# A change to a kernel

A Trainium2 kernel in raw Bass. Each change is traced through the code before it is run; then its result is given, and at the end why.

## The inputs

From the reference program:

~~~python
D_MODEL = 1024
BATCH = 1
SEQ = 1024
DEPTH = 1
DEC_BATCH = 8
DEC_SEQ = 4
PAST_LEN = 512
PAGE_SIZE = 128
N_BRANCH = 4
BRANCH_W = D_MODEL // 4
H_A = 4
HD_A = BRANCH_W // H_A
Q_BLOCK = 128
SB_BIAS_INIT = -8.0
H_B = 4
DK_B = BRANCH_W // H_B
DV_B = BRANCH_W // H_B
CHUNK_B = 64
W_C = BRANCH_W
H_C = 4
CONV_C = 4
RG_C = 8.0
W_D = BRANCH_W
POOL_WINDOWS = (2, 4, 8, 16)
POOL_G = len(POOL_WINDOWS)
POOL_HIST = max(POOL_WINDOWS) - 1
D_FF = 2816
CONV_F = 3
D_PLE = 256
EPS = 1e-6
IN_SIZES = (BRANCH_W,) * 10 + (N_BRANCH * D_MODEL,)
F32 = jnp.float32
kernel_name = 'hybrid_sb_hgrn2_rglru_pool_decoder_step'
~~~

The reference program's inputs, by name, type and shape:

~~~text
x_prompt: float32 [1, 1024, 1024]
x_sample: float32 [8, 4, 1024]
cache_k: float32 [1, 40, 128, 4, 64]
cache_v: float32 [1, 40, 128, 4, 64]
state_hgrn: float32 [1, 8, 4, 64, 64]
state_rglru_h: float32 [1, 8, 256]
state_rglru_conv: float32 [1, 8, 3, 256]
state_pool: float32 [1, 8, 15, 256]
state_ffn_conv: float32 [1, 8, 2, 5632]
page_table: int32 [8, 4]
p_prompt: float32 [1, 1, 1024, 256]
p_sample: float32 [1, 8, 4, 256]
norm_mix: float32 [1, 1024]
w_in: float32 [1, 1024, 6656]
q_norm: float32 [1, 64]
k_norm: float32 [1, 64]
sb_bias: float32 [1, 4]
lb_logits: float32 [1, 256]
hgrn_norm: float32 [1, 64]
conv_c_w: float32 [1, 4, 256]
conv_c_b: float32 [1, 256]
w_rg_a: float32 [1, 4, 64, 64]
b_rg_a: float32 [1, 256]
w_rg_x: float32 [1, 4, 64, 64]
b_rg_x: float32 [1, 256]
lam: float32 [1, 256]
w_pool: float32 [1, 4, 64, 64]
pool_scale: float32 [1, 256]
w_branch: float32 [1, 4, 256, 1024]
w_out: float32 [1, 1024, 1024]
norm_ffn: float32 [1, 1024]
w_up: float32 [1, 1024, 5632]
conv_f_w: float32 [1, 3, 5632]
conv_f_b: float32 [1, 5632]
w_down: float32 [1, 2816, 1024]
norm_ple: float32 [1, 1024]
w_ple_gate: float32 [1, 1024, 1024]
w_ple: float32 [1, 256, 1024]
~~~

## The kernel

This version passes the check below. Parts that the changes do not touch are left out, as marked.

~~~python
from contextlib import ExitStack
import numpy as np
import concourse.bass as bass
from concourse import mybir
F32 = mybir.dt.float32
F32R = mybir.dt.float32r
I32 = mybir.dt.int32
ALU = mybir.AluOpType
ACT = mybir.ActivationFunctionType
ds = bass.ds
P = 128
D = 1024
SEQ = 1024
DB, DL = 8, 4
NS = DB * DL
T = SEQ + NS
KD = D // P
# ... lines 18 to 21 left out
PAST = PAGES * P
# ... lines 23 to 27 left out
CH = 128
NCH = SEQ // CH
# ... lines 30 to 33 left out
XD, GC, GB, QA = range(8, 16, 2)
# ... lines 35 to 45 left out
LEVELS = (64, 32, 16, 8, 4, 2, 1)
NL = len(LEVELS) + 1
# ... lines 48 to 53 left out
PAR, NPAR = table(("norm_mix", KD), ("norm_ffn", KD), ("norm_ple", KD), ("conv_c_w", 8), ("conv_c_b", 2),
                  ("b_rg_a", 2), ("b_rg_x", 2), ("lam", 2), ("pool_scale", 2), ("q_norm", 1), ("k_norm", 1),
# ... lines 56 to 72 left out
SPLITS = ZB + FILLS
MLO, ULO = SPLITS, SPLITS + 4 * LATE
PLACES = (("states0", 2), ("levels0", 8), ("out0", 3), ("start1", 4), ("states1", 2), ("levels1", 8), ("out1", 2),
          ("norms", 6), ("steps", 13))
# ... lines 77 to 87 stand in the diff
def item_of(n):
    return n if n < SAMPLE_ITEM else n + 1
TURNS = [0]
for s_ in range(ITEMS):
# ... lines 92 to 94 left out
def parts(place):
    first = 0
    for name, n in PLACES:
        if name == place:
            return range(first, first + n)
        first += n
    assert False, place
assert sum(n for _, n in PLACES) == 3 * FILLS
USERS = ("XC0", "XC1", "XD0", "XD1", "GC0", "GC1", "C00", "C01", "FB0", "FB1", "D0", "D1", "QB0", "QB1", "C10", "C11",
         "IB0", "IB1", "GB0", "GB1", "VA0", "VA1")
RING = ("XD0", "XD1", "GC0", "GC1", "FB0", "FB1", "QB0", "QB1", "IB0", "IB1", "GB0", "GB1", "VA0", "VA1")
# ... lines 106 to 133 left out
def program(nc, a, o):
    with ExitStack() as ctx:
# ... lines 136 to 138 left out
        def S(name):
            if name not in sems:
                sems[name] = ctx.enter_context(nc.semaphore(name))
            return sems[name]
# ... lines 143 to 147 left out
        small = sb("small", [P, 96])
# ... lines 149 to 151 left out
        BIG = sb("BIG", [P, 16 * T + NR])
# ... lines 153 to 155 left out
        Z = BIG[:, 0:16 * T].rearrange("p (c t) -> p c t", c=16)
        R0 = 16 * T
        ps = [ctx.enter_context(nc.psum_tensor(f"ps{s}", [P, 1536], F32)) for s in range(2)]
        pst = [ctx.enter_context(nc.psum_tensor(f"pst{s}", [P, 512], F32)) for s in range(2)]
# ... lines 160 to 165 left out
        def pc(name, j=0, n=1):
            return par[:, PAR[name] + j:PAR[name] + j + n]
# ... lines 168 to 186 left out
        xs = Region().take(KD, T)
# ... lines 188 to 190 left out
        SS, SQ, RS = Z[:, XD + 1, :], Z[:, GC:GC + 2, :], Z[:, QA, :]
# ... lines 192 to 206 left out
        FB = r.take(2, T)
        QB = r.take(2, T)
        XC = FB
# ... lines 210 to 213 left out
        Sall = r.take(NCH, P)
# ... lines 215 to 218 left out
        KF, QF = Z[:, GC:GC + 2, :], Z[:, QA:QA + 2, :]
# ... lines 220 to 244 left out
        MIX = r.take(KD, T)
# ... lines 246 to 256 left out
        ACC = Region(r.at - R0 + 4 * KD * P).take(T)
        Hh, Hl = rounded("Hh", -8 * T, KD, T), rounded("Hl", 0, KD, T)
# ... lines 259 to 290 left out
        def slab(s):
            return ps[s].rearrange("p (g t) -> p g t", g=3)[:, :, 0:SPAN]
        def spans(x):
            return (x.rearrange("p o (g t) -> p (o g) t", g=3) if len(x.shape) == 3 else
                    x.rearrange("p (g t) -> p g t", g=3))
# ... lines 296 to 303 left out
        def _(sp):
# ... lines 305 to 309 left out
            for k in range(KD):
                if k < len(ZW_PIECES):
                    z_weights(k)
                sp.dma_start(xs[:, k, :], a["x"][k]).then_inc(S(f"x_in{X_SEMS[k]}"), 16)
# ... lines 314 to 330 left out
            def out(name, src, idx=None):
                nonlocal outs
                dst = o[name] if idx is None else o[name][idx]
                sp.dma_start(dst, src).then_inc(S("stored"), 16)
                outs += 16
            def z_wait(user):
                sp.wait_ge(S(f"z_free{USERS.index(user) % 2}"), USERS.index(user) // 2 + 1)
            sp.wait_ge(S("xc_done"), 2)
# ... lines 339 to 341 left out
            sp.wait_ge(S("xc_done"), 4)
# ... lines 343 to 352 left out
            sp.dma_start(spill[0], Z[:, XD:XD + 2, :]).then_inc(S("d_rows"), 16)
            sp.wait_ge(S("c_scanned"), 2)
            sp.wait_ge(S("c_out"), 2)
            sp.dma_start(spill[1], Z[:, GC:GC + 2, :]).then_inc(S("c_rows"), 16)
# ... lines 357 to 377 left out
            sp.dma_start(Z[:, KA:KA + 2, :], gates[0:2].rearrange("n p t -> p n t")).then_inc(S("zk_in0"), 16)
            sp.dma_start(Z[:, QA:QA + 2, :], gates[2:4].rearrange("n p t -> p n t")).then_inc(S("zk_in1"), 16)
            sp.wait_ge(S("pt_in"), 16)
            def page_in(n):
                src, dst = ("ck", kp) if n < DB else ("cv", vp)
# ... lines 383 to 415 left out
            sp.dma_start(Z[:, XD:XD + 2, :], spill[0]).then_inc(S("d_rows"), 16)
            sp.wait_ge(S("page_used"), 2 * DB)
            sp.dma_start(Z[:, GC:GC + 2, :], spill[1]).then_inc(S("c_rows"), 16)
# ... lines 419 to 505 left out
        def _(pe):
# ... lines 507 to 517 left out
            def fill(p, halves=(0, 1)):
                u, part = divmod(p, 3)
                if 0 in halves:
                    if part == 0:
                        pe.wait_ge(S("w_lo"), ZB + u + 1)
                    if fill_before(p):
                        pe.wait_ge(S("gate_out"), fill_before(p))
# ... lines 525 to 549 left out
            for k in range(KD):
                if k in (0, 2, 4):
                    pe.wait_ge(S("zw_lo"), k // 2 + 1)
                pe.wait_ge(S("h_hi"), k + 1)
# ... lines 554 to 558 left out
                pe.wait_ge(S("h_lo"), k + 1)
# ... lines 560 to 573 left out
            def slot_of(user):
                n = USERS.index(user)
                pe.wait_ge(S(f"z_free{n % 2}"), n // 2)
                return n % 2
            def block_z(user):
                r = RING.index(user)
                pe.wait_ge(S("w_lo"), r + 1)
                w = (gate_u[:, 0], gate_u[:, 1]) if user == "GC0" else (Uh[:, r % 2], Ul[:, r % 2])
                dense3(slot_of(user), w, (chunks(Hh), chunks(Hl)), KD, ("h_lo", KD) if user == "GC0" else None)\
                    .then_inc(S("z_done"), 1)
            def unit(user, w, x, ready):
                pe.wait_ge(S("cd_ready"), ready)
                whole(slot_of(user), w, x).then_inc(S("cd_done"), 1)
            def turned_v(n, x):
                for g in range(3):
                    m = 3 * n + g
                    if m >= 2:
                        pe.wait_ge(S("vt_free"), m - 1)
                    for c in range(4 * g, min(4 * g + 4, NCH + 1)):
                        w = P if c < NCH else NS
                        ins = nc.tensor.transpose(pst[m % 2][0:w, (c % 4) * P:(c % 4) * P + P], x[:, c * P:c * P + w],
# ... lines 595 to 601 stand in the diff
                        slot_of(("XD0", "XD1")[s])
                        pe.wait_ge(S("w_lo"), s + 1)
                    for w, x in ((Uh, Hh), (Uh, Hl), (Ul, Hh)):
                        for g, (t0, n) in enumerate(SPANS):
                            ins = nc.tensor.matmul(psb(3 * s + g), w[:, s, k], x[:, k, t0:t0 + n],
                                                   start=(k == 0 and w is Uh and x is Hh),
                                                   stop=(k == KD - 1 and w is Ul))
                    if k == KD - 1:
                        ins.then_inc(S("z_done"), 1)
# ... lines 611 to 618 left out
            block_z("FB1")
            for i in range(2):
                unit(f"D{i}", wpool[:, i], Z[:, XD + i], 3 + i)
# ... lines 622 to 627 left out
            pe.wait_ge(S("z_free0"), USERS.index("IB0") // 2 + 1)
            turned_v(0, turn[:, 0])
            block_z("GB0")
            pe.wait_ge(S("z_free1"), USERS.index("IB1") // 2 + 1)
# ... lines 632 to 635 left out
            for i in range(2):
                pe.wait_ge(S(f"z_free{i}"), USERS.index(f"VA{i}") // 2 + 1)
                turned_v(2 + i, turn[:, i])
            pe.wait_ge(S("vt_free"), 12)
            for i in range(2):
# ... lines 641 to 696 left out
                pe.wait_ge(S("b_afree"), 4 * NL * (i + 1))
# ... lines 698 to 719 left out
                pe.wait_ge(S("gate_out"), parts(f"out{i}")[-1] + 1)
# ... lines 721 to 725 left out
            for j in range(4):
                if j == 0:
                    pe.wait_ge(S("gate_out"), parts("norms")[-2] + 1)
# ... lines 729 to 761 left out
            def transposes(s):
# ... lines 763 to 765 left out
                for g in range(TURNS[s], TURNS[s + 1]):
                    if g >= 2:
                        pe.wait_ge(S("a_tfree"), g - 1)
                    elif g == 0:
                        pe.wait_ge(S("gate_out"), parts("norms")[-1] + 1)
# ... lines 771 to 792 left out
            def filler_free(s):
                done = [f for f in FILL_STEPS if f < s]
                if done:
                    pe.wait_ge(S("gate_out"), parts("steps")[len(done) - 1] + 1)
# ... lines 797 to 1035 left out
        def _(act):
            link = Link(act, S("act_chain"))
            def rstd(src, dst):
                link(nc.scalar.activation(spans(dst), src, ACT.Ln, bias=epsc))
                return nc.scalar.activation(dst, dst, ACT.Exp, scale=-0.5)
            epsc = small[:, 90:91]
            def z_high(p):
                k0, k1 = ZW_PIECES[p]
                act.wait_ge(S(("zk_in0", "zk_in1", "zw_in")[p]), 16)
                nc.scalar.activation(zh[:, :, k0:k1], zw[:, :, k0:k1], ACT.Copy).then_inc(S("zw_hi"), 1)
            act.preload_act_table_set("natural_log_exp_and_others")
            act.wait_ge(S("lam_steps"), 1)
            act.wait_ge(S("params_in"), 16)
            for k in range(KD):
# ... lines 1050 to 1052 left out
                nc.scalar.activation(Hh[:, k], xs[:, k, :], ACT.Copy, scale=pc("norm_mix", k)).then_inc(S("h_hi"), 1)
                if k >= 2:
                    act.wait_ge(S("n1_ss"), k - 1)
                nc.scalar.activation(SQ[:, k % 2], xs[:, k, :], ACT.Square).then_inc(S("n1_sq"), 1)
# ... lines 1057 to 1069 stand in the diff
                    act.wait_ge(S("zc_done"), 3 + k)
# ... lines 1071 to 1080 stand in the diff
                if i:
                    act.wait_ge(S("c_scanned"), i)
                for g, (dst, bias) in enumerate(((cR, "b_rg_a"), (cI, "b_rg_x"))):
                    act.wait_ge(S("cd_done"), (1, 5)[i] + g)
                    nc.scalar.activation(spans(dst), slab(g), ACT.Sigmoid, bias=pc(bias, i)).then_inc(S(f"z_free{g}"), 1)
                for g in range(2):
                    z_wait(f"C{i}{g}")
            def decay(i):
                link(nc.scalar.activation(cA, cR, ACT.Exp, scale=small[:, 20 + i:21 + i]))
                nc.scalar.activation(cB, cA, ACT.Square).then_inc(S("c_a"), 1)
                nc.scalar.activation(cR, cR, ACT.Tanh, scale=small[:, 22 + i:23 + i]).then_inc(S("c_a"), 1)
# ... lines 1092 to 1094 left out
            def gelu(i):
                z_wait(f"GC{i}")
                nc.scalar.activation(Z[:, GC + i, :], Z[:, GC + i, :], ACT.Gelu_apprx_tanh).then_inc(S("c_gelu"), 1)
            def turned_v(n):
                for g in range(3):
                    m = 3 * n + g
                    act.wait_ge(S("vt_done"), m + 1)
                    j, t0, nt, w = (n + 2) % 4, 4 * g, (4, 4, 1)[g], (P, P, NS)[g]
                    nc.scalar.activation(VT[0:w, t0:t0 + nt, j * P:j * P + P],
# ... lines 1104 to 1119 stand in the diff
                nc.scalar.activation(spans(Z[:, XD + i, :]), slab(i), ACT.Copy, scale=pc("pool_scale", i))\
                    .then_inc(S(f"z_free{i}"), 1)
            for i in range(2):
                z_out(f"QB{i}", QB[:, i])
            rates(1)
            decay(1)
            z_out("IB0", turn[:, 0])
            root(1)
            gelu(1)
            z_out("IB1", turn[:, 1])
            act.wait_ge(S("pool_read"), 2)
            turned_v(0)
            z_out("GB0", Z[:, GB, :])
            turned_v(1)
            z_out("GB1", Z[:, GB + 1, :])
            def gate_out(p):
                act.wait_ge(S("gate_done"), p + 1)
                if p >= 2:
                    act.wait_ge(S(f"gate_stored{p % 2}"), 16 * (p // 2))
                nc.scalar.activation(gstage[:, p % 2], psb(fill_bank(p)), ACT.Copy).then_inc(S("gate_out"), 1)
                act.wait_ge(S("gate_out"), p + 1)
                act.dma_start(gates[p // 3, :, (p % 3) * PART:(p % 3) * PART + PART], gstage[:, p % 2])\
                    .then_inc(S(f"gate_stored{p % 2}"), 16)
            def before(i):
                f, q, g = FB[:, i], QB[:, i], Z[:, GB + i, :]
                if i == 0:
                    act.wait_ge(S("d_rows"), 16)
                    for user in ("FB0", "QB0", "GB0"):
                        z_wait(user)
                    for user in ("FB1", "QB1", "GB1"):
                        z_wait(user)
# ... lines 1151 to 1159 left out
                nc.scalar.activation(f, f, ACT.Sigmoid, scale=-1.0).then_inc(S("b_acts"), 1)
# ... lines 1161 to 1165 left out
                nc.scalar.activation(bE, b, ACT.Exp).then_inc(S("b_acts"), 1)
                nc.scalar.activation(bdec[:, 0:8], b[:, CH - 1:SEQ:CH], ACT.Exp).then_inc(S("b_acts"), 1)
                nc.scalar.activation(bdec[:, 8:16], b[:, SEQ + DL - 1:T:DL], ACT.Exp).then_inc(S("b_acts"), 1)
                act.wait_ge(S("b_pre"), 7 * i + 5)
                nc.scalar.activation(bE, bd_, ACT.Exp, scale=-1.0).then_inc(S("b_acts"), 1)
                if i:
                    for p in parts("start1")[2:]:
                        gate_out(p)
            for i in range(2):
                before(i)
                if i == 0:
                    for j in range(2):
                        z_out(f"VA{j}", turn[:, j])
                    for j in range(2):
                        turned_v(2 + j)
                    act.wait_ge(S("c_rows"), 16)
                for g in range(3):
                    act.wait_ge(S("b_tdone"), 3 * i + g + 1)
                    w = min(4, NCH + 1 - 4 * g) * P
# ... lines 1185 to 1193 stand in the diff
                    if l == 0:
                        act.wait_ge(S("b_u"), i + 1)
                    dv = bd_[:, 0:nt].rearrange("p (n h m) -> p n h m", h=2, m=m)
                    kv = KF[:, l % 2, 0:nt].rearrange("p (n h m) -> p n h m", h=2, m=m)
# ... lines 1198 to 1205 stand in the diff
                act.wait_ge(S("b_factors"), 7 * (i + 1))
                nc.scalar.activation(bE[:, 0:SEQ], ps[0][:, 0:SEQ], ACT.Square).then_inc(S("b_osq"), 1)
                nc.scalar.activation(bE[:, SEQ:T], pst[1][:, 0:NS], ACT.Square).then_inc(S("b_osq"), 1)
                for p in parts(f"out{i}"):
                    gate_out(p)
                act.wait_ge(S("b_ms"), i + 1)
                rstd(slab(1), bE).then_inc(S("b_rs"), 1)
            def a_rs(j):
# ... lines 1214 to 1216 left out
                rstd(slab(j % 2), nrs[j % 2]).then_inc(S("a_rs"), 1)
            order = (KA, KA + 1, QA, QA + 1)
            for p in parts("norms")[:-1]:
                gate_out(p)
            act.wait_ge(S("b_over"), 2)
            for j in range(4):
# ... lines 1223 to 1225 left out
                nc.scalar.activation(nsq[j % 2], Z[:, order[j], :], ACT.Square).then_inc(S("a_sq"), 1)
# ... lines 1227 to 1230 left out
            nc.scalar.activation(spans(nrs[1]), slab(1), ACT.Ln, bias=epsc).then_inc(S("a_ln"), 1)
            act.wait_ge(S("a_ln"), 1)
            nc.scalar.activation(nrs[1], nrs[1], ACT.Exp, scale=-0.5).then_inc(S("a_rs"), 1)
# ... lines 1234 to 1253 left out
            def turned(s):
                n = head_of(s)
                for g in range(TURNS[s], TURNS[s + 1]):
                    j0 = 4 * (g - TURNS[s])
                    act.wait_ge(S("a_tdone"), g + 1)
                    if n is None:
                        dst, src = (wTs, pst[g % 2][:, 0:PAST]) if j0 == 0 else (wTn, pst[g % 2][0:NS, 0:P])
                    else:
# ... lines 1262 to 1264 left out
                        dst, src = wT[n % 3][:, j0 * P:j0 * P + w], pst[g % 2][:, 0:w]
                    nc.scalar.activation(dst, src, ACT.Copy).then_inc(S("a_tfree"), 1)
            for s in range(ITEMS + 3):
# ... lines 1268 to 1273 left out
                if s - 2 == SCORES_AT[0]:
                    act.wait_ge(S("as_sc"), 1)
                    nc.scalar.activation(sc[:, 0:PAST], ps[1][:, 1024:1024 + PAST], ACT.Copy).then_inc(S("as_out"), 1)
# ... lines 1277 to 1285 left out
            def late_high(i, v):
                act.wait_ge(S(f"uw_in{v % 2}"), i * (16 * LATES[v % 2]) + 16 * (v // 2 + 2))
                nc.scalar.activation(Uh[:, v % 2], uraw[:, v % 2], ACT.Copy).then_inc(S("late_hi"), 1)
            def branch_high(i, q):
                act.wait_ge(S("mw_in"), i * 32 + (16 * q + 16))
                wait_prior(act, S("m_proj"), i * 8 - 4 if q == 0 else i * 8)
                nc.scalar.activation(mwh[:, q], mwb, ACT.Copy).then_inc(S("mw_hi"), 1)
            def row_high(u):
# ... lines 1294 to 1298 left out
                for r_ in range(2):
                    nc.scalar.activation(Bh[:, 2 * n + r_], Z[:, BRANCH_AT[n] + r_, :], ACT.Copy).then_inc(S("b_hi"), 1)
# ... lines 1301 to 1326 left out
            def tile_high(r, half):
                act.wait_ge(S(f"uw_in{half}"), r * 16 + 16 * (4 * LATES[half] + 2))
                nc.scalar.activation(Uh[:, half], uraw[:, half], ACT.Copy).then_inc(S("late_hi"), 1)
            for k in range(KD):
# ... lines 1331 to 1336 left out
                nc.scalar.activation(Hh[:, k], mixed(k), ACT.Copy).then_inc(S("mix_hi"), 1)
            def spread(c, scale, done):
# ... lines 1339 to 1341 left out
                nc.scalar.activation(nh(c), raw[:, c], ACT.Copy).then_inc(S("n_hi"), 1)
# ... lines 1343 to 1357 left out
            nc.scalar.activation(nRS, nRS, ACT.Exp, scale=-0.5).then_inc(S("norm_rs"), 1)
            act.wait_ge(S("tables_in"), 64)
            def u_round(i, last=False):
# ... lines 1361 to 1363 left out
                for q in range(2):
                    for half in range(2):
# ... lines 1366 to 1377 left out
                        nc.scalar.activation(fo[:, :, 0:2], src[:, SEQ - 2:SEQ].rearrange("p (o e) -> p o e", o=1),
                                             ACT.Copy).then_inc(S(f"u_read{half}"), 1)
# ... lines 1380 to 1385 left out
                        if q == 1 and half == 0:
# ... lines 1387 to 1391 left out
                            else:
                                wait_prior(act, S("d_done"), i * PIECES)
                                nc.scalar.activation(Dh, draw, ACT.Copy).then_inc(S("d_hi"), 1)
# ... lines 1395 to 1410 left out
            nc.scalar.activation(Dh[:, :, FIRST_D:KD], draw[:, :, FIRST_D:KD], ACT.Copy).then_inc(S("d_hi"), 1)
# ... lines 1412 to 1419 left out
            for q in range(2):
                nc.scalar.activation(Dh[:, :, q:q + 1], draw[:, :, q:q + 1], ACT.Copy).then_inc(S("d_hi"), 1)
            act.wait_ge(S("pe_in"), 16)
            nc.scalar.activation(Gh, V, ACT.Copy).then_inc(S("mix_hi"), 1)
# ... lines 1424 to 1427 left out
            nc.scalar.activation(nRS, nRS, ACT.Exp, scale=-0.5).then_inc(S("norm_rs"), 1)
            def p_round(i, last=False):
                for q in range(2):
                    act.wait_ge(S("p_gate"), i * 2 + (q + 1))
                    if not last:
                        act.wait_ge(S(f"uw_in{q}"), i * 16 + 16 * (4 * LATES[q] + PLE + 3))
                        nc.scalar.activation(Uh[:, q], uraw[:, q], ACT.Copy).then_inc(S("late_hi"), 1)
                    act.wait_ge(S("p_gfree"), i * 2 + (q + 1))
                    nc.scalar.activation(sigp[:, q], sigp[:, q], ACT.Sigmoid).then_inc(S("p_sig"), 1)
                    if not last:
                        act.wait_ge(S(f"u_done{q}"), i + (PLE + 1))
                        src = draw[:, :, q + 2:q + 3] if isinstance(i, int) else draw[:, :, ds(i * 2 + (q + 2), 1)]
                        nc.scalar.activation(Dh[:, :, q:q + 1], src, ACT.Copy).then_inc(S("d_hi"), 1)
            rounds(act, 3, p_round)
            p_round(3, True)
        @block.vector
        def _(dve):
            v = nc.vector
# ... lines 1446 to 1451 stand in the diff
                v.tensor_tensor(zl[:, :, k0:k1], zw[:, :, k0:k1], zh[:, :, k0:k1].bitcast(F32), ALU.subtract)\
                    .then_inc(S("zw_lo"), 1)
            def x_low(k):
                dve.wait_ge(S("h_hi"), k + 1)
                v.scalar_tensor_tensor(Hl[:, k], xs[:, k, :], pc("norm_mix", k), Hh[:, k].bitcast(F32), ALU.mult,
                                       ALU.subtract).then_inc(S("h_lo"), 1)
            def sum_square(k):
# ... lines 1459 to 1461 left out
                else:
                    dve.wait_ge(S("n1_ss"), k)
                    v.tensor_tensor(SS, SS, SQ[:, k % 2], ALU.add).then_inc(S("n1_ss"), 1)
            for k in range(KD):
                if k < len(ZW_PIECES):
                    z_low(k)
                x_low(k)
# ... lines 1469 to 1492 stand in the diff
            link(v.reciprocal(p_, p_))
            link(v.tensor_tensor(s_, e_, p_, ALU.mult))
            link(v.tensor_tensor(s2, s_, s_, ALU.mult))
            link(v.tensor_scalar(p_, s2, 1.0 / 17, None, ALU.mult))
            for n in range(7, 0, -1):
                link(v.scalar_tensor_tensor(p_, p_, 1.0 / (2 * n + 1), s2, ALU.add, ALU.mult))
            link(v.tensor_scalar(p_, p_, 1.0, 2.0, ALU.add, ALU.mult))
            link(v.tensor_tensor(p_, p_, s_, ALU.mult))
            link(v.tensor_tensor(p_, p_, small[:, 0:2], ALU.add))
# ... lines 1502 to 1507 stand in the diff
                x, y = XC[:, i], cX[:, i]
                w = [pc("conv_c_w", 2 * j + i) for j in range(4)]
                link(v.tensor_copy(cext[:, :, 0:3], chist[:, i]),
                     v.tensor_copy(cext[:, :, 3:7], x[:, SEQ:T].rearrange("p (b t) -> p b t", b=DB)))
                ys = y[:, SEQ:T].rearrange("p (b t) -> p b t", b=DB)
                link(v.tensor_scalar(y[:, 0:SEQ], x[:, 0:SEQ], w[3], pc("conv_c_b", i), ALU.mult, ALU.add),
                     v.tensor_scalar(ys, cext[:, :, 3:7], w[3], pc("conv_c_b", i), ALU.mult, ALU.add))
                for j in (2, 1, 0):
                    d = 3 - j
# ... lines 1517 to 1525 stand in the diff
                dEs = dE[:, HIST + SEQ:EXT].rearrange("p (b t) -> p b t", b=DB)
                if i == 0:
                    dve.wait_ge(S("h_lo"), 2 * KD)
# ... lines 1529 to 1532 left out
                src, dst = dE, dF
                for w in ((1, 2), (1, 2, 4, 8))[i]:
                    top = w == (2, 8)[i]
                    if top:
                        link(v.tensor_tensor(dst[HD:P, 2 * w - 1:EXT], src[HD:P, 2 * w - 1:EXT],
                                             src[HD:P, w - 1:EXT - w], ALU.add),
                             v.tensor_copy(dst[0:HD, HIST:EXT], src[0:HD, HIST:EXT]))
                    else:
                        link(v.tensor_tensor(dst[:, 2 * w - 1:EXT], src[:, 2 * w - 1:EXT], src[:, w - 1:EXT - w],
                                             ALU.add))
                    src, dst = dst, src
# ... lines 1544 to 1551 left out
                dve.sem_inc(S("cd_ready"), 1)
                dve.sem_inc(S("pool_read"), 1)
            for i in range(2):
                dve.wait_ge(S("c_a"), 2 * i + 2)
                v.scalar_tensor_tensor(cB, cB, 1.0, cR, ALU.add, ALU.mult).then_inc(S("c_1ma2"), 1)
# ... lines 1557 to 1567 left out
                v.tensor_tensor(Z[:, GC + i, :], Z[:, GC + i, :], cX[:, i], ALU.mult).then_inc(S("c_out"), 1)
# ... lines 1569 to 1573 left out
            for i in range(2):
# ... lines 1575 to 1580 left out
                v.tensor_tensor_scan(b, rmask, b, 0.0, ALU.mult, ALU.add).then_inc(S("b_pre"), 1)
# ... lines 1582 to 1592 left out
                link(v.tensor_tensor(dp, bp, bp[:, :, CH - 1:CH].to_broadcast([P, NCH, CH]), ALU.subtract),
                     v.tensor_tensor(dss, bs, bs[:, :, DL - 1:DL].to_broadcast([P, DB, DL]), ALU.subtract))
# ... lines 1595 to 1598 left out
                for bb in range(DB):
                    ins = v.tensor_scalar(vbd[0:NS, bb, :], VT[0:NS, NCH, HW + i * P:HW + i * P + P],
# ... lines 1601 to 1607 left out
                dve.wait_ge(S("vt_free"), 12)
                UBp = QF[:, 1, 0:NCH * P].rearrange("p (c m) -> p c m", c=NCH)
                bdb = cc("bd").rearrange("p (o m) -> p o m", o=1).to_broadcast([P, NCH, P])
                up = ps[0][:, 0:SEQ].rearrange("p (c m) -> p c m", c=NCH)
# ... lines 1612 to 1623 stand in the diff
                    for bb in range(DB):
                        v.scalar_tensor_tensor(vbd[:, bb, :], S0[:, bb, :], bdec[:, 8 + bb:9 + bb], vbd[:, bb, :],
                                               ALU.mult, ALU.add).then_inc(S("b_states"), 1)
                def differences(l, m):
                    if l:
                        dve.wait_ge(S("b_exps"), 2 * (len(LEVELS) * i + l))
                    nt = T if m <= 2 else SEQ
                    bv = b[:, 0:nt].rearrange("p (n w) -> p n w", w=2 * m)
                    dv = bd_[:, 0:nt].rearrange("p (n w) -> p n w", w=2 * m)
                    if l >= 2:
                        dve.wait_ge(S("b_adone"), 4 * (NL * i + l - 1))
                    if l >= 7:
                        dve.wait_ge(S("b_sdone"), 6 * i + 2 * (l - 6))
                    v.tensor_tensor(dv, bv, bv[:, :, m - 1:m].to_broadcast([P, nt // (2 * m), 2 * m]), ALU.subtract)\
                        .then_inc(S("b_diff"), 1)
                def factors(l, m):
                    nt = T if m <= 2 else SEQ
                    dve.wait_ge(S("b_exps"), 2 * (len(LEVELS) * i + l + 1))
                    if l == 0:
                        dve.wait_ge(S("vt_free"), 12)
                    def halves(x):
                        return x[:, 0:nt].rearrange("p (n h m) -> p n h m", h=2, m=m)
                    kv = halves(KF[:, l % 2])[:, :, 0, :]
                    link(v.tensor_tensor(kv, kv, halves(kk)[:, :, 0, :], ALU.mult),
                         v.tensor_tensor(halves(QF[:, l % 2])[:, :, 1, :], halves(qq)[:, :, 1, :],
                                         halves(bE)[:, :, 1, :], ALU.mult))
                    dve.sem_inc(S("b_factors"), 1)
                def select(l):
                    n = NL * i + l
                    for g in range(4):
                        cg, hh = divmod(g, 2)
                        dve.wait_ge(S("b_adone"), 4 * n + g + 1)
                        bank = ps[hh][:, cg * 512:cg * 512 + 512].rearrange("p (c m) -> p c m", c=4)
                        v.copy_predicated(att[:, 4 * cg:4 * cg + 4, hh, :],
                                          masks[:, l:l + 1, :].to_broadcast([P, 4, P]), bank).then_inc(S("b_afree"), 1)
                    if l >= 5:
                        for hh in range(2):
# ... lines 1661 to 1673 stand in the diff
                dve.wait_ge(S("b_odone"), i + 1)
                dve.wait_ge(S("b_osq"), 2 * i + 2)
                link(v.tensor_tensor(gg[:, 0:SEQ], gg[:, 0:SEQ], ps[0][:, 0:SEQ], ALU.mult),
                     v.tensor_tensor(gg[:, SEQ:T], gg[:, SEQ:T], pst[1][:, 0:NS], ALU.mult))
                dve.wait_ge(S("b_rs"), i + 1)
                dve.wait_ge(S("states_stored"), i + 1)
                link(v.scalar_tensor_tensor(gg, gg, pc("hgrn_norm"), bE, ALU.mult, ALU.mult))
# ... lines 1681 to 1686 left out
            for j in range(4):
                dve.wait_ge(S("a_rs"), j + 1)
                if j < 2:
                    link(v.scalar_tensor_tensor(Z[:, KA + j, :], Z[:, KA + j, :], pc("k_norm"), rs[j % 2], ALU.mult,
                                                ALU.mult))
                else:
                    link(v.scalar_tensor_tensor(Z[:, QA + j - 2, :], Z[:, QA + j - 2, :], pc("q_norm"), rs[j % 2],
# ... lines 1694 to 1749 left out
            def mixed_low(k):
                dve.wait_ge(S("mix_hi"), k + 1)
                v.tensor_tensor(Ml[:, k], mixed(k), Hh[:, k].bitcast(F32), ALU.subtract).then_inc(S("mix_lo"), 1)
            def row_low(u):
                n = TURN_OF[u]
                for r_ in range(2):
                    dve.wait_ge(S("b_hi"), 2 * u + r_ + 1)
                    v.tensor_tensor(Bl[:, BRANCH_AT[n] - 8 + r_], Z[:, BRANCH_AT[n] + r_, :],
                                    Bh[:, 2 * n + r_].bitcast(F32), ALU.subtract).then_inc(S("b_lo"), 1)
            def m_round(i, last=False):
# ... lines 1760 to 1763 left out
                for u in range(8):
# ... lines 1765 to 1779 left out
                    else:
                        dst = ACC if n < 3 else MIX[:, KD - 1] if last and u == 7 else sig
                        v.tensor_tensor(dst, ACC, sig, ALU.add).then_inc(S("m_added"), 1)
# ... lines 1783 to 1789 left out
            def low(c, done):
                dve.wait_ge(S("n_hi"), done + c + 1)
                v.tensor_tensor(Fl[:, c], raw[:, c], nh(c).bitcast(F32), ALU.subtract).then_inc(S("n2_h"), 1)
            for c in range(KD):
# ... lines 1794 to 1796 left out
                v.tensor_tensor(spans(X[:, c]), spans(X[:, c]), slab(q), ALU.add).then_inc(S("r_added"), 1)
                low(c, 0)
                if c < KD - 1:
# ... lines 1800 to 1802 left out
                    else:
                        dve.wait_ge(S("r_ss"), c)
                        v.tensor_tensor(nSS, nSS, nSQ, ALU.add).then_inc(S("r_ss"), 1)
            def add_down(n):
                x = X[:, n // 3, (n % 3) * SPAN:(n % 3) * SPAN + SPAN]
                v.tensor_tensor(x, x, psb(DOWN_BANKS[n % 8]), ALU.add).then_inc(S("d_added"), 1)
            dve.wait_ge(S("tables_in"), 64)
            def u_round(i):
                first, last = isinstance(i, int) and i == 0, isinstance(i, int) and i == 10
                for q in range(2):
# ... lines 1813 to 1823 left out
                    for half in range(2):
# ... lines 1825 to 1827 left out
                        elif half == 0:
                            dve.wait_ge(S("norm_rs"), 2)
# ... lines 1830 to 1836 left out
                        ys, xs = y[:, SEQ:T].rearrange("p (b t) -> p b t", b=DB), x[:, SEQ:T].rearrange("p (b t) -> p b t", b=DB)
# ... lines 1838 to 1865 left out
            def square_sum(d):
# ... lines 1867 to 1869 left out
                else:
                    dve.wait_ge(S("r_ss"), KD - 1 + d)
                    v.tensor_tensor(dSS, dSS, dSQ, ALU.add).then_inc(S("r_ss"), 1)
# ... lines 1873 to 1881 left out
            def p_round(i):
                for q in range(2):
                    c = i * 2 + q
                    if isinstance(i, int) and q == 0:
                        dve.wait_ge(S("g_ready"), NF)
                        dve.wait_ge(S("norm_rs"), 3)
                    dve.wait_ge(S("p_gate"), i * 2 + (q + 1))
                    v.tensor_tensor(spans(sigp[:, q]), slab(0), spans(nRS), ALU.mult).then_inc(S("p_gfree"), 1)
                    dve.wait_ge(S("p_sig"), i * 2 + (q + 1))
                    dve.wait_ge(S(f"u_done{q}"), i + (PLE + 1))
                    v.tensor_tensor(spans(sigp[:, q]), spans(sigp[:, q]), slab(1), ALU.mult).then_inc(S("p_efree"), 1)
# ... lines 1893 to 1895 left out
                    v.tensor_tensor(yout[:, q:q + 1, :], x, sigp[:, q:q + 1, :], ALU.add).then_inc(S("y_ready"), 1)
            rounds(dve, 4, p_round)
        @block.gpsimd
        def _(pool):
            def split(r_):
# ... lines 1901 to 1907 left out
                elif r_ > 2:
                    if r_ - 2 < ZB:
                        pool.wait_ge(S("z_done"), r_ - 1)
# ... lines 1911 to 1936 left out
            def branch_low(i, q):
                pool.wait_ge(S("mw_hi"), i * 2 + (q + 1))
                nc.gpsimd.tensor_tensor(mwl[:, q], mwb, mwh[:, q].bitcast(F32), ALU.subtract).then_inc(S("mw_lo"), 1)
# ... lines 1940 to 1956 left out
            def o_low(i):
                for half in range(2):
                    tile_low(i, half)
                    if isinstance(i, int) and half == 0:
                        pool.wait_ge(S("mix_hi"), MIX_POOL + 1)
                        nc.gpsimd.tensor_tensor(Ml[:, MIX_POOL], MIX[:, MIX_POOL], Hh[:, MIX_POOL].bitcast(F32),
                                                ALU.subtract).then_inc(S("mix_lo4"), 1)
            rounds(pool, UP + 1, o_low)
            def w_round(i, last=False):
# ... lines 1966 to 1970 left out
                if last:
                    nc.gpsimd.tensor_tensor(Dl[:, :, 0:FIRST_D], draw[:, :, 0:FIRST_D],
                                            Dh[:, :, 0:FIRST_D].bitcast(F32), ALU.subtract).then_inc(S("d_lo"), 1)
                    pool.wait_ge(S("split_hi"), NF - 1)
                    nc.gpsimd.tensor_tensor(Gl[:, 0], dSQ, Gh[:, 0].bitcast(F32), ALU.subtract).then_inc(S("d_lo"), 1)
# ... lines 1976 to 1979 left out
                else:
                    nc.gpsimd.tensor_tensor(Dl, draw, Dh.bitcast(F32), ALU.subtract).then_inc(S("d_lo"), 1)
# ... lines 1982 to 1985 left out
            def p_low(i):
# ... lines 1987 to 1992 left out
                if isinstance(i, int):
                    pool.wait_ge(S("mix_hi"), KD + 1)
                    nc.gpsimd.tensor_tensor(Gl, V, Gh.bitcast(F32), ALU.subtract).then_inc(S("g_ready"), 1)
            def y_round(i):
                for q in range(2):
                    pool.wait_ge(S("y_ready"), i * 2 + (q + 1))
                    dst = (o["y"][i * 2 + q] if isinstance(i, int) else
                           o["y"][ds(i * 2 + q, 1)].rearrange("o p t -> (o p) t"))
                    pool.dma_start(dst, yout[:, q]).then_inc(S(f"y_out{q}"), 16)
# ... lines 2002 to 2125 left out
~~~

## The check

Each version is built for the chip and then run in the instruction-level simulator with its race detector on. The run must end, and the outputs must be finite and agree with the reference within bounds. A version can fail by a data race, a semaphore race, a deadlock, NaN or inf, wrong values, a read of memory that it has not written, or a refusal by the build. The simulator fills memory that was never written with NaN and refuses most reads of bytes that still belong to an earlier tile.

## Change 1, to the kernel above

~~~diff
--- before.py
+++ after.py
@@ -77,11 +77,11 @@
 TWO_BANKS = 34
 SAMPLE_ITEM = 20
 ITEMS = 4 * NCH + 1
-SCORES_AT = (4, 10)
-NEW_AFTER = 4
+SCORES_AT = (4, 12)
+NEW_AFTER = 6
 VALUES_AT = (26, 32)
 SHORT = 8
-FILL_STEPS = {s: j for j, s in enumerate((0, 2, 6, 8, 12, 14, 16, 18, 20, 22, 24, 28, 30))}
+FILL_STEPS = {s: j for j, s in enumerate((0, 2, 6, 8, 10, 14, 16, 18, 20, 22, 24, 28, 30))}
 PV_ORDER = (0, 2, 4, 6, 1, 3, 5, 7)
 def head_of(s):
     return s if s < SAMPLE_ITEM else None if s == SAMPLE_ITEM else s - 1
@@ -595,7 +595,7 @@
                                                   cc("ident"))
                     ins.then_inc(S("vt_done"), 1)
             for k in range(KD):
-                if k == 2:
+                if k == 1:
                     mean_square()
                 for s in range(2):
                     if k == 0:
@@ -1057,13 +1057,17 @@
             for i in range(2):
                 act.wait_ge(S("zc_done"), 1 + i)
                 nc.scalar.activation(spans(XC[:, i]), slab(i), ACT.Copy).then_inc(S(f"z_free{i}"), 1)
+            act.wait_ge(S("lam_steps"), 2)
+            nc.scalar.activation(small[:, 4:6], small[:, 2:4], ACT.Exp, scale=-1.0).then_inc(S("c_exp"), 1)
             for g, (t0, n) in enumerate(SPANS):
                 act.wait_ge(S("norm_sum"), g + 1)
                 nc.scalar.activation(RS[:, t0:t0 + n], pst[g % 2][:, 0:n], ACT.Ln, bias=epsc).then_inc(S("n1_ln"), 1)
             act.wait_ge(S("n1_ln"), 3)
             nc.scalar.activation(RS, RS, ACT.Exp, scale=-0.5).then_inc(S("norm_rs"), 1)
-            act.wait_ge(S("lam_steps"), 2)
-            nc.scalar.activation(small[:, 4:6], small[:, 2:4], ACT.Exp, scale=-1.0).then_inc(S("c_exp"), 1)
+            def z_out(user, dst):
+                act.wait_ge(S("z_done"), RING.index(user) + 1)
+                nc.scalar.activation(spans(dst), slab(USERS.index(user) % 2), ACT.Copy)\
+                    .then_inc(S(f"z_free{USERS.index(user) % 2}"), 1)
             for k in range(KD):
                 act.wait_ge(S("h_n"), k + 1)
                 if k < KD - 1:
@@ -1071,10 +1075,8 @@
                 else:
                     act.wait_ge(S("z_done"), 2)
                 nc.scalar.activation(Hh[:, k], xs[:, k, :], ACT.Copy).then_inc(S("h_hi"), 1)
-            def z_out(user, dst):
-                act.wait_ge(S("z_done"), RING.index(user) + 1)
-                nc.scalar.activation(spans(dst), slab(USERS.index(user) % 2), ACT.Copy)\
-                    .then_inc(S(f"z_free{USERS.index(user) % 2}"), 1)
+                if 5 <= k < 7:
+                    z_out(f"XD{k - 5}", Z[:, XD + k - 5, :])
             def z_wait(user):
                 act.wait_ge(S(f"z_free{USERS.index(user) % 2}"), USERS.index(user) // 2 + 1)
             def rates(i):
@@ -1104,16 +1106,14 @@
                                          pst[m % 2][0:w, 0:nt * P].rearrange("p (c m) -> p c m", c=nt), ACT.Copy)\
                         .then_inc(S("vt_free"), 1)
             for i in range(2):
-                z_out(f"XD{i}", Z[:, XD + i, :])
-            for i in range(2):
                 z_out(f"GC{i}", Z[:, GC + i, :])
             act.wait_ge(S("lam_steps"), 3)
             rates(0)
             decay(0)
             act.wait_ge(S("raw_stored"), 1)
             z_out("FB0", FB[:, 0])
+            z_out("FB1", FB[:, 1])
             root(0)
-            z_out("FB1", FB[:, 1])
             gelu(0)
             for i in range(2):
                 act.wait_ge(S("cd_done"), 3 + i)
@@ -1185,9 +1185,7 @@
                     m = P if g < 2 else NS
                     nc.scalar.activation(kdt[0:m, 4 * g:4 * g + w // P, :].rearrange("p c m -> p (c m)"),
                                          pst[(3 * i + g) % 2][0:m, 0:w], ACT.Copy).then_inc(S("b_tfree"), 1)
-                for p in parts(f"states{i}"):
-                    gate_out(p)
-                for l, m in enumerate(LEVELS):
+                def exponents(l, m):
                     n = len(LEVELS) * i + l
                     nt = T if m <= 2 else SEQ
                     act.wait_ge(S("b_diff"), n + 1)
@@ -1198,8 +1196,12 @@
                     ev = bE[:, 0:nt].rearrange("p (n h m) -> p n h m", h=2, m=m)
                     nc.scalar.activation(kv[:, :, 0, :], dv[:, :, 0, :], ACT.Exp, scale=-1.0).then_inc(S("b_exps"), 1)
                     nc.scalar.activation(ev[:, :, 1, :], dv[:, :, 1, :], ACT.Exp).then_inc(S("b_exps"), 1)
-                    if l:
-                        gate_out(parts(f"levels{i}")[l - 1])
+                exponents(0, LEVELS[0])
+                for p in parts(f"states{i}"):
+                    gate_out(p)
+                for l, m in enumerate(LEVELS[1:]):
+                    exponents(l + 1, m)
+                    gate_out(parts(f"levels{i}")[l])
                 for p in parts(f"levels{i}")[NL - 2:]:
                     gate_out(p)
                 act.wait_ge(S("b_odone"), i + 1)
@@ -1446,6 +1448,9 @@
             link = Link(dve, S("dve_chain"))
             v.memset(small[:, 90:91], EPS).then_inc(S("lam_steps"), 1)
             dve.wait_ge(S("params_in"), 16)
+            link(v.tensor_scalar(small[:, 0:2], pc("lam", 0, 2), -1.0, 0.0, ALU.mult, ALU.max))
+            v.scalar_tensor_tensor(small[:, 2:4], small[:, 0:2], 2.0, pc("lam", 0, 2), ALU.mult, ALU.add)\
+                .then_inc(S("lam_steps"), 1)
             def z_low(p):
                 k0, k1 = ZW_PIECES[p]
                 dve.wait_ge(S("zw_hi"), p + 1)
@@ -1469,24 +1474,6 @@
                 if k:
                     sum_square(k - 1)
             sum_square(KD - 1)
-            link(v.tensor_scalar(small[:, 0:2], pc("lam", 0, 2), -1.0, 0.0, ALU.mult, ALU.max))
-            v.scalar_tensor_tensor(small[:, 2:4], small[:, 0:2], 2.0, pc("lam", 0, 2), ALU.mult, ALU.add)\
-                .then_inc(S("lam_steps"), 1)
-            dve.wait_ge(S("norm_rs"), 1)
-            def h_norm(k):
-                v.scalar_tensor_tensor(xs[:, k, :], xs[:, k, :], pc("norm_mix", k), RS, ALU.mult, ALU.mult)\
-                    .then_inc(S("h_n"), 1)
-            def h_low(k):
-                dve.wait_ge(S("h_hi"), KD + k + 1)
-                v.tensor_tensor(Hl[:, k], xs[:, k, :], Hh[:, k].bitcast(F32), ALU.subtract).then_inc(S("h_lo"), 1)
-            h_norm(0)
-            for k in range(KD):
-                if k < KD - 1:
-                    h_norm(k + 1)
-                h_low(k)
-            for i in range(2):
-                dve.wait_ge(S(f"z_free{i}"), 1)
-                v.tensor_tensor(XC[:, i], XC[:, i], RS, ALU.mult).then_inc(S("xc_done"), 1)
             dve.wait_ge(S("c_exp"), 1)
             e_, s_, s2, p_ = small[:, 4:6], small[:, 6:8], small[:, 8:10], small[:, 10:12]
             link(v.tensor_scalar(p_, e_, 2.0, None, ALU.add))
@@ -1502,6 +1489,24 @@
             link(v.tensor_scalar(small[:, 20:22], p_, -8.0, None, ALU.mult),
                  v.tensor_scalar(small[:, 22:24], p_, 8.0, None, ALU.mult))
             dve.sem_inc(S("lam_steps"), 1)
+            dve.wait_ge(S("norm_rs"), 1)
+            for i in range(2):
+                dve.wait_ge(S(f"z_free{i}"), 1)
+                v.tensor_tensor(XC[:, i], XC[:, i], RS, ALU.mult).then_inc(S("xc_done"), 1)
+            def h_norm(k):
+                v.scalar_tensor_tensor(xs[:, k, :], xs[:, k, :], pc("norm_mix", k), RS, ALU.mult, ALU.mult)\
+                    .then_inc(S("h_n"), 1)
+            def h_low(k):
+                dve.wait_ge(S("h_hi"), KD + k + 1)
+                v.tensor_tensor(Hl[:, k], xs[:, k, :], Hh[:, k].bitcast(F32), ALU.subtract).then_inc(S("h_lo"), 1)
+            h_norm(0)
+            for k in range(KD):
+                if k < KD - 1:
+                    h_norm(k + 1)
+                h_low(k)
+            for i in range(2):
+                dve.wait_ge(S(f"z_free{i}"), USERS.index(f"XD{i}") // 2 + 1)
+                v.tensor_tensor(Z[:, XD + i, :], Z[:, XD + i, :], RS, ALU.mult).then_inc(S("xc_done"), 1)
             dve.wait_ge(S("cd_in"), 96)
             for i in range(2):
                 dve.wait_ge(S("xc_done"), i + 1)
@@ -1517,9 +1522,6 @@
                     link(v.scalar_tensor_tensor(y[:, d:SEQ], x[:, 0:SEQ - d], w[j], y[:, d:SEQ], ALU.mult, ALU.add),
                          v.scalar_tensor_tensor(ys, cext[:, :, j:j + 4], w[j], ys, ALU.mult, ALU.add))
                 dve.sem_inc(S("cd_ready"), 1)
-            for i in range(2):
-                dve.wait_ge(S(f"z_free{i}"), USERS.index(f"XD{i}") // 2 + 1)
-                v.tensor_tensor(Z[:, XD + i, :], Z[:, XD + i, :], RS, ALU.mult).then_inc(S("xc_done"), 1)
             for i in range(2):
                 dve.wait_ge(S("xc_done"), 3 + i)
                 x = Z[:, XD + i, :]
@@ -1612,12 +1614,11 @@
                 us_ = ps[1][:, 0:SEQ].rearrange("p (c m) -> p c m", c=NCH)
                 v.tensor_tensor(UBp, up, bdb, ALU.mult).then_inc(S("b_ufree"), 1)
                 v.tensor_tensor(vbd, us_, bdb, ALU.mult).then_inc(S("b_ufree"), 1)
-                def prompt_states():
+                def prompt_states(cs):
                     dve.wait_ge(S("b_ufree"), 2 * i + 1)
-                    link(v.tensor_copy(Sall[:, 0, :], UBp[:, 0, :]))
-                    for c in range(1, NCH):
+                    for c in cs:
                         link(v.scalar_tensor_tensor(Sall[:, c, :], Sall[:, c - 1, :], bdec[:, c:c + 1], UBp[:, c, :],
-                                                    ALU.mult, ALU.add))
+                                                    ALU.mult, ALU.add) if c else v.tensor_copy(Sall[:, 0, :], UBp[:, 0, :]))
                 def sample_states():
                     dve.wait_ge(S("b_ufree"), 2 * i + 2)
                     dve.wait_ge(S("s0_in"), 16 * (i + 1))
@@ -1661,13 +1662,17 @@
                             dve.wait_ge(S("b_sdone"), 6 * i + 2 * (l - 5) + hh + 1)
                             v.copy_predicated(atts[0:NS, hh, :], smasks[:, l - 5, :], pst[hh][0:NS, 0:NS])\
                                 .then_inc(S("b_sfree"), 1)
-                for l in range(NL + 1):
+                differences(0, LEVELS[0])
+                prompt_states(range(3))
+                factors(0, LEVELS[0])
+                differences(1, LEVELS[1])
+                prompt_states(range(3, NCH))
+                select(0)
+                factors(1, LEVELS[1])
+                for l in range(2, NL + 1):
                     if l < NL - 1:
                         differences(l, LEVELS[l])
-                    if l >= 1:
-                        select(l - 1)
-                    else:
-                        prompt_states()
+                    select(l - 1)
                     if l < NL - 1:
                         factors(l, LEVELS[l])
                 sample_states()
~~~

### Trace

1. The hunks, in order.
 - Constants: `SCORES_AT` becomes (4, 12), `NEW_AFTER` 6, and `FILL_STEPS` trades step 12 for 10.
 - PE: `mean_square()` runs at k == 1 instead of 2 (pst banks, `norm_sum`).
 - ACT: the `c_exp` exponential moves ahead of the Ln loop, and `z_out` is defined earlier.
 - ACT: `z_out("XD0")` and `z_out("XD1")` move into the Hh loop at k = 5 and 6 (ps[0], ps[1], Z[XD], Z[XD+1]).
 - ACT: `z_out("FB1", FB[:, 1])` moves from after `root(0)` to before it.
 - ACT: `exponents(0)` moves before the states fills.
 - DVE: the `lam` steps move to the front and the softplus chain before `norm_rs`.
 - DVE: the XC scaling moves before `h_norm`, and the XD scaling (`xc_done` 3, 4) before the convolution.
 - DVE: `prompt_states` splits into 0..2 and 3..7 around `factors(0)` and `differences(1)`.

2. Constants. The fill steps are still 13, matching ("steps", 13). Steps 4 and 12 are now both the score steps and absent from the fills, as 4 and 10 were before. The code using `NEW_AFTER` is left out, so this stays open.

3. PE `mean_square` at k = 1. It needs SS complete, which DVE finishes in `sum_square(KD - 1)` before any wait on `c_exp` or `norm_rs`. The XD matmuls write psb(0..5), while ACT's Ln reads show the sum in pst. `psb(3 * s + g)` with s in 0..1 covers ps only for these matmuls. No shared bank appears.

4. `lam_steps` and `c_exp`. DVE: memset gives 1, then `scalar_tensor_tensor` gives 2. ACT waits for 1 at its start and for 2 after the XC copies. DVE then waits `c_exp` 1. Can this circle? ACT's XC copies need `zc_done` 1 and 2, which need `h_lo` from `x_low`, issued earlier on DVE. No circle. small[:, 0:2] is written before it is read at the end of the chain, and `lam_steps` 3 follows the linked writes, before `rates(0)`.

5. XD `z_out` in the Hh loop. At k = 5 ACT has waited `h_n` 6 and `zc_done` 8, then waits `z_done` 1, reached by PE at its k = 7, s = 0. The printed PE loop takes no wait on the second pass of `h_hi`, so PE reaches it. USERS index of XD0 is 2, slot 0, `z_free0` goes 1 to 2; XD1 likewise takes `z_free1` to 2 at k = 6. Does writing Z[:, XD + 1] hit SS? SS is the same row, but ACT has passed `norm_sum` 3, so PE has finished reading it. At k = 7 ACT waits `z_done` 2, already met. This closes.

6. DVE normalisation order. h_norm(0), then for k: h_norm(k+1), h_low(k) with `h_hi` 8+k+1. ACT at k = 5 increments `h_hi` to 14 before its `z_out`, so h_low(5) proceeds. After h_low(7), DVE waits `z_free0` and `z_free1` at 2, both given by then. `xc_done` therefore counts 1, 2 before `h_norm`, and 3, 4 before the convolution loop. RS is read for XD earlier than before, which shortens its life.

7. What did the old position of `xc_done` 4 guard? Old DVE order: conv 0, conv 1, then XD scaling. So `xc_done` 4 implied that both convolutions had been issued after one another, their links passed. SP has `sp.wait_ge(S("xc_done"), 4)`, and ACT waits `raw_stored` 1 before FB0. `raw_stored` is incremented in lines left out, but its printed neighbours hang on `xc_done`. New DVE order puts `xc_done` 4 before conv 0, so it no longer says anything about the convolution.

8. Who needed that? `XC = FB`: the convolution reads `x, y = XC[:, i], cX[:, i]`, and `z_out("FB0", FB[:, 0])` and `z_out("FB1", FB[:, 1])` overwrite the same bytes.
 - FB0: ACT has gone through `rates(0)`, waiting `cd_done` 1 and 2. Those come from `unit` C00 and C01, which wait `cd_ready`, at least 1 since they need cX[:, 0]. `cd_ready` 1 is issued after conv 0's last link. XC[:, 0] has been read; FB0 is ordered.
 - FB1: the reader is conv 1, whose end is `cd_ready` 2.

9. Waits before the new FB1 write, one by one. `z_done` ≥ RING.index("FB1")+1 = 6: PE's FB1 block waits `z_free1` ≥ 7//2 = 3 (C01 freed by `rates(0)`) and `w_lo` 6; neither needs conv 1. `z_out` GC0, GC1: `z_done` 3, 4. `lam_steps` 3: before the convolution. `decay(0)`: links on ACT's own chain. `raw_stored` 1: step 7, no longer after conv 1. On PE, `block_z("FB1")` precedes the D units with ready 3, so their wait does not help either.

10. Did `root(0)` carry the order before? Its lines are left out, but it consumes the DVE result `c_1ma2`, issued in the loop `dve.wait_ge(S("c_a"), 2 * i + 2)` after both convolutions and both pools. The old FB1 write followed it, a second guard. The hunk moves the write in front of it, so both guards go at once. DVE's reads of XC[:, 1] (tensor_copy to cext, tensor_scalar, the three scalar_tensor_tensor taps) and ACT's write of FB[:, 1] have nothing printed between them. The Trainium skill's architecture overview says engines run in parallel and meet only through semaphores. The one left-out escape is a C0 unit waiting `cd_ready` 2 or an SP wait on it before `raw_stored`.

11. HGRN part. `exponents(0)` needs `b_diff` and `b_u`. Could PE sit in a states fill needing `gate_out`? For i = 1, states are parts 17 and 18, and ACT has put out 0..16 by then; a two-bank alternation would ask for at most 17. For i = 0 the fills are 0 and 1, with at most none or one earlier. The exact `fill_before` is left out. UBp lies in QF[:, 1]; factors(0) writes QF[:, 0], and `prompt_states(range(3, NCH))` precedes factors(1), with links. `differences(1)` waits `b_exps` 2(7i+1), which exponents(0) gives. The select order stays 0, 1, ..., 7.

12. Weighing. Most moves close. The forecast fault is the write of FB[:, 1] by ACT against conv 1's reads of XC[:, 1] on DVE, since `xc_done` 4 came forward and `root(0)` went behind. A detector that follows semaphore order should report it as a data race even where timing is kind, before values are compared. The doubt is only the left-out lines of step 10.

Verdict before the run: it fails with a data race (chance of passing: 22 in 100).

### Result

The version failed with a data race.

~~~text
RaceCondition: Single-core race (core 0)
WRITE(BIG) without proper synchronization with prior op READ(BIG) which is DVE instruction #71, but this WRITE is only synchronized with DVE instructions through #69.
Prior Instruction I-11164 : DVE TensorCopy out=[dt.float32@BIG_set+40163:[[40328, 128], [7, 8], [1, 4]]] in=[dt.float32@BIG_set+30848:[[40328, 128], [1, 32]]]  update:S[dve_chain]++1
Current Instruction I-9667 : ACT Activation wait:S[z_done]>=6 out=[dt.float32@BIG_set+29824:[[40328, 128], [1, 1056]]] in=[dt.float32@ps1_set:[[1536, 128], [512, 3], [1, 352]], 0, 1, 0] func=ActivationFunctionType.Copy  update:S[z_free1]++1
~~~

## Trying a fix

Steps 8 to 10 found it: the message's write starts at 29824, FB[:, 1]; DVE #71 reads from 30848 = 29824 + 1024, conv 1's sample-column copy into `cext`. ACT is ordered only through #69. A repair must order conv 1's end before this write; `cd_ready` 2 marks it.

~~~diff
--- before.py
+++ after.py
@@ -1113,4 +1113,5 @@
             act.wait_ge(S("raw_stored"), 1)
             z_out("FB0", FB[:, 0])
+            act.wait_ge(S("cd_ready"), 2)
             z_out("FB1", FB[:, 1])
             root(0)
~~~

DVE raises `cd_ready` to 2 after conv 1's linked reads, so the FB1 write follows all of them. Conv 1's printed waits need nothing that ACT issues after FB1, so no circle appears, and the later increments follow the counted ones on DVE. FB1 stays before `root(0)`. The remaining risks are a left-out buffer that shares FB1's bytes with the pooling, the unseen use of `NEW_AFTER`, and the reordered HGRN states. They weigh less than the closed fault. Chance of passing: 73 in 100.

The patched version passed the check.

The run bears out the missing order between convolution 1's reads and ACT's FB1 write; the patched version was not run on a chip. The wait cures the fault. It holds that write, and what ACT issues after it, until convolution 1 has ended, and keeps the write before `root(0)`. Putting the write back behind `root(0)` is another place, but takes back that move and rests on left-out lines. No run tested the other hunks alone.

## Why change 1 failed

The deciding rule, that a write must be ordered after another engine's read of the same bytes, comes from the message. In the starting kernel `root(0)` likely gave that order, and perhaps the chain through `raw_stored` did too; the lines of both are left out. A chip could let FB1 overwrite convolution 1's input (not run).

The trace in hindsight. The forecast was right, and step 10 decided it. One number is false, in step 9: the FB1 block "waits `z_free1` ≥ 7//2 = 3". FB1 has index 9 in `USERS`, so `slot_of` waits for 9//2 = 4, which is the value that C01's release gives. The argument stands, since that wait still does not need convolution 1. Steps 7 and 10 rested on left-out lines for `raw_stored`, the C0 units and `root(0)`; the message settles step 10's escape, since none of them ordered ACT after the read. Steps 2 and 11 left `NEW_AFTER` and `fill_before` open; the patched version passed with both as they are.

To carry over. When a write that reuses another name's bytes is moved earlier on its engine, or the increments its waits rely on move ahead of the readers, list the remaining waits and check that one follows the last read on the other engine.
